# A change to a kernel

A Trainium2 kernel in Tile for eight cores. Each change is traced through the code before it is run; then its result is given, and at the end why.

## The inputs

From the reference program:

~~~python
D_MODEL = 2048
BATCH = 1
SEQ = 256
DEPTH = 1
D_MLSTM = D_MODEL // 2
N_MLSTM_HEADS = 4
DV_HEAD = D_MLSTM // N_MLSTM_HEADS
DQK_HEAD = DV_HEAD // 2
D_QK = N_MLSTM_HEADS * DQK_HEAD
MLSTM_CHUNK = 128
CONV_WIDTH = 4
D_GMLP = D_MODEL - D_MLSTM
N_GMLP_GROUPS = 8
GMLP_GROUP = D_GMLP // N_GMLP_GROUPS
SPATIAL_CHUNK = 128
D_FF = 5632
N_SUBLAYERS = 3
N_MOD = 3
EPS = 1e-6
D_IN = 2 * D_QK + 2 * D_MLSTM + 2 * N_MLSTM_HEADS + 2 * D_GMLP
SPLITS = tuple(np.cumsum([D_QK, D_QK, D_MLSTM, D_MLSTM, N_MLSTM_HEADS, N_MLSTM_HEADS, D_GMLP])[:].tolist())
kernel_name = "hymba_style_mlstm_gmlp_macaron_adaln"
_first_inputs = setup_float32
_narrow_inputs = setup_float32
~~~

The reference program's inputs, by name, type and shape, before any split over the cores:

~~~text
x: bfloat16 [1, 256, 2048]
c: bfloat16 [1, 2048]
w_ada: bfloat16 [1, 2048, 18432]
b_ada: bfloat16 [1, 18432]
g_pre: bfloat16 [1, 3, 2048]
g_post: bfloat16 [1, 3, 2048]
w_ff_gate: bfloat16 [1, 2, 2048, 5632]
w_ff_up: bfloat16 [1, 2, 2048, 5632]
w_ff_down: bfloat16 [1, 2, 5632, 2048]
w_in: bfloat16 [1, 2048, 5128]
conv_w: bfloat16 [1, 4, 1024]
conv_b: bfloat16 [1, 1024]
b_igate: bfloat16 [1, 4]
b_fgate: bfloat16 [1, 4]
g_mhnorm: bfloat16 [1, 4, 256]
gmlp_ln_g: bfloat16 [1, 1024]
gmlp_ln_b: bfloat16 [1, 1024]
w_spatial: bfloat16 [1, 8, 128, 128]
b_spatial: bfloat16 [1, 8, 128]
w_out: bfloat16 [1, 2048, 2048]
~~~

## The kernel

This version passes the check below.

~~~python
import numpy as np
from concourse import mybir
import concourse.bass as bass
BF = mybir.dt.bfloat16
F32 = mybir.dt.float32
AF = mybir.ActivationFunctionType
ALU = mybir.AluOpType
AX = mybir.AxisListType
CORE = ("core_a", "core_b", "hbm")
EPS = 1e-6
GRP = [list(range(8))]
LNEXP = "natural_log_exp_and_others"
GELU = "gelu_apprx_tanh_and_others"
SILU = "silu_and_others"
KSC = 0.25 * 128 ** -0.5
def input_shard_spec():
    return {
        "w_ada": (None, CORE, None),
        "c": (None, CORE),
        "w_ff_gate": (None, None, None, CORE),
        "w_ff_up": (None, None, None, CORE),
        "w_ff_down": (None, None, CORE, None),
        "w_spatial": (None, CORE, None, None),
        "b_spatial": (None, CORE, None),
        "gmlp_ln_g": (None, CORE),
        "gmlp_ln_b": (None, CORE),
        "g_mhnorm": (None, ("core_a", "core_b"), "hbm"),
        "b_igate": (None, ("core_a", "core_b")),
        "b_fgate": (None, ("core_a", "core_b")),
    }
def kernel(tc, ins, outs):
    nc = tc.nc
    with (
        tc.sbuf_pool(name="one", bufs=1) as one,
        tc.sbuf_pool(name="two", bufs=2) as two,
        tc.sbuf_pool(name="ada", bufs=12) as adap,
        tc.psum_pool(name="acc", bufs=3) as accp,
        tc.psum_pool(name="sm", bufs=2) as smp,
    ):
        Kernel(tc, nc, ins, outs, one, two, adap, accp, smp).run()
class Ordered:
    def __init__(self, tc, eng):
        self._tc, self._eng = tc, eng
    def __getattr__(self, name):
        f = getattr(self._eng, name)
        def call(*a, **k):
            return self._tc.keep_in_program_order(f(*a, **k))
        return call
class Engines:
    def __init__(self, tc):
        nc = tc.nc
        self.tensor, self.vector, self.scalar = (Ordered(tc, e) for e in (nc.tensor, nc.vector, nc.scalar))
        self.sync, self.gpsimd, self.inline_tensor = nc.sync, nc.gpsimd, nc.inline_tensor
class Kernel:
    def __init__(self, tc, nc, ins, outs, one, two, adap, accp, smp):
        self.tc, self.nc, self.ins, self.out = tc, Engines(tc), ins, outs[0]
        self.one, self.two, self.adap, self.accp, self.smp = one, two, adap, accp, smp
        self.loads = []
        self.pid = nc.sync.partition_id()
    def mm(self, *a, **k):
        return self.nc.tensor.matmul(*a, **k)
    def tr(self, *a, **k):
        return self.nc.tensor.transpose(*a, **k)
    def act(self, out, in_, func, **k):
        return self.nc.scalar.activation(out, in_, func, **k)
    def table(self, name):
        self.nc.scalar.preload_act_table_set(name)
    def newton_rstd(self, out, in_, scale, steps=3):
        nc = self.nc
        n = out.shape[1]
        I32 = mybir.dt.int32
        x = self.two.tile([128, n], F32, name="nwx", tag=f"nwx{n}")
        y = self.two.tile([128, n], F32, name="nwy", tag=f"nwy{n}")
        t = self.two.tile([128, n], F32, name="nwt", tag=f"nwt{n}")
        nc.vector.tensor_scalar(out=x[:], in0=in_, scalar1=scale, scalar2=EPS, op0=ALU.mult, op1=ALU.add)
        nc.vector.tensor_scalar(out=y[:].bitcast(I32), in0=x[:].bitcast(I32), scalar1=-0.5, scalar2=1597463007.0, op0=ALU.mult, op1=ALU.add)
        for i in range(steps):
            nc.vector.tensor_tensor(t[:], y[:], y[:], op=ALU.mult)
            nc.vector.scalar_tensor_tensor(t[:], t[:], -0.5, x[:], op0=ALU.mult, op1=ALU.mult)
            nc.vector.scalar_tensor_tensor(out if i == steps - 1 else y[:], t[:], 1.5, y[:], op0=ALU.add, op1=ALU.mult)
    def load(self, out, in_, depth=3):
        ins = self.nc.sync.dma_start(out=out, in_=in_)
        if depth and len(self.loads) >= depth:
            self.tc.add_manual_dep(
                ins.ins, self.loads[-depth].ins.name,
                mybir.DependencyInfo(mybir.DependencyClass.Sync, mybir.DependencyReason.DATA),
                reason="limit queued loads",
            )
        self.loads.append(ins)
        return ins
    def bank(self, half):
        return self.accp.tile([128, 512], F32, name=f"acc{half}", tag=f"acc{half}")
    def sm(self, dtype=F32):
        return self.smp.tile([128, 512 if dtype == F32 else 1024], dtype, name="sm", tag="sm")
    def exchange(self, dst, src, pattern, stream):
        with self.tc.collective(replica_groups=GRP, shared_outs=[dst], sems=1, stream=stream) as cc:
            (sem,) = cc.sems
            kind = "rearrange" if "(S p)" in pattern else "repeat"
            cc.remote_dma_broadcast_einops(dst, src, remote_sem=sem, **{kind: pattern})
            cc.wait_inc(sem, 16, acquire=[dst])
    def setup(self):
        nc, one, ins = self.nc, self.one, self.ins
        tab = np.zeros((128, 272), np.float32)
        tab[:, 0:128] = np.eye(128)
        tab[:, 128:256] = np.triu(np.ones((128, 128)))
        for i in range(128):
            tab[i, 256 + i % 16] = 1.0
        self.c_bf = one.tile([128, 2], BF, name="c_bf")
        nc.scalar.dma_start(out=self.c_bf[:], in_=ins["c"][0, :].rearrange("(p k) -> p k", k=2))
        self.ctab = one.tile([128, 272], F32, name="tab")
        nc.sync.dma_start(out=self.ctab[:], in_=nc.inline_tensor(tab, name="ctab")[:, :])
        self.identf = self.ctab[:, 0:128]
        self.U01 = self.ctab[:, 128:256]
        self.ident = one.tile([128, 128], BF, name="ident")
        nc.vector.tensor_copy(self.ident[:], self.ctab[:, 0:128])
        self.gsel = one.tile([128, 16], BF, name="gsel")
        nc.vector.tensor_copy(self.gsel[:], self.ctab[:, 256:272])
        self.ones = one.tile([128, 128], BF, name="ones")
        nc.vector.memset(self.ones[:], 1.0)
        self.eps = one.tile([128, 1], F32, name="eps")
        nc.vector.memset(self.eps[:], EPS)
        self.onec = one.tile([128, 1], F32, name="onec")
        nc.vector.memset(self.onec[:], 1.0)
        self.load_rows()
        self.silc = one.tile([128, 2], BF, name="silc")
        self.act(self.silc[:], self.c_bf[:], AF.Silu)
        self.wgu = one.tile([128, 16, 1408], BF, name="wgu")
        self.wd = one.tile([128, 6, 2048], BF, name="wd")
        nc.gpsimd.memset(self.wd[0:64, 0, :], 0.0)
        self.modT = one.tile([128, 144], F32, name="modT")
        self.der = {}
    def load_rows(self):
        nc, one, ins = self.nc, self.one, self.ins
        b = ins["b_ada"][0, :].rearrange("(q f) -> q f", f=128)
        self.rows1 = one.tile([128, 128], BF, name="rows1")
        nc.scalar.dma_start(out=self.rows1[:], in_=b[0:128, :])
        self.rows2 = one.tile([128, 128], BF, name="rows2")
        nc.scalar.dma_start(out=self.rows2[0:16, :], in_=b[128:144, :])
        nc.scalar.dma_start(out=self.rows2[16:64, :], in_=ins["g_pre"][0].rearrange("s (q f) -> (s q) f", f=128))
        nc.scalar.dma_start(out=self.rows2[64:112, :], in_=ins["g_post"][0].rearrange("s (q f) -> (s q) f", f=128))
    def rows_T(self):
        nc = self.nc
        ps = self.sm(BF)
        self.tr(ps[:, 0:128], self.rows1[:], self.ident[:])
        self.tr(ps[:, 128:240], self.rows2[0:112, :], self.ident[0:112, 0:112])
        self.bT = self.one.tile([128, 240], F32, name="bT")
        nc.vector.tensor_copy(self.bT[:], ps[:, 0:240])
    def ada_load(self, c0, n):
        tiles = []
        for i in range(2 * n):
            t = self.adap.tile([128, 2, 512], BF, name="wada", tag="wada")
            lo = c0 * 1024 + i * 512
            self.load(t[:], self.ins["w_ada"][0, :, lo:lo + 512].rearrange("(p k) c -> p k c", k=2), depth=4)
            tiles.append(t)
        return tiles
    def ada_mm(self, tiles, ps):
        for i, t in enumerate(tiles):
            for j in range(4):
                for k in range(2):
                    self.mm(ps[:, i * 4 + j:i * 4 + j + 1], lhsT=t[:, k, j * 128:(j + 1) * 128],
                                          rhs=self.silc[:, k:k + 1], start=k == 0, stop=k == 1)
    def ada_send(self, c0, n, ps):
        w = n * 8
        src = self.one.tile([128, w], F32, name=f"mods{c0}")
        self.nc.vector.tensor_copy(src[:], ps[:, 0:w])
        dst = self.one.tile([128, 8, w], F32, name=f"modr{c0}")
        self.exchange(dst[:], src[:], "R p f -> S p R f", "M")
        return dst
    def ada_fin(self, c0, n, dst):
        nc, w = self.nc, n * 8
        red = self.one.tile([128, w], F32, name=f"modq{c0}")
        nc.vector.tensor_reduce(red[:], dst[:].rearrange("p r f -> p f r"), axis=AX.X, op=ALU.add)
        nc.vector.tensor_tensor(self.modT[:, c0 * 8:c0 * 8 + w], red[:], self.bT[:, c0 * 8:c0 * 8 + w], op=ALU.add)
    def mods(self, m):
        return self.modT[:, m * 16:(m + 1) * 16]
    def derive_s(self, j):
        t = self.one.tile([128, 16], F32, name=f"s{j}")
        self.nc.vector.scalar_tensor_tensor(t[:], self.mods(j * 3 + 1), 1.0, self.bT[:, 144 + j * 16:160 + j * 16], op0=ALU.add, op1=ALU.mult)
        self.der["s", j] = t
        self.der["sh", j] = self.mods(j * 3)
    def derive_g(self, j, coef):
        t = self.one.tile([128, 16], F32, name=f"gg{j}")
        self.nc.vector.scalar_tensor_tensor(t[:], self.mods(j * 3 + 2), coef, self.bT[:, 192 + j * 16:208 + j * 16], op0=ALU.mult, op1=ALU.mult)
        self.der["gg", j] = t
    def rstd(self, out, in_, scale):
        p, n = out.shape[0], out.shape[1]
        t = self.two.tile([128, 16], F32, name="lnt", tag="lnt")
        self.act(t[:p, :n], in_, AF.Ln, bias=self.eps[:p, :], scale=scale)
        self.act(out, t[:p, :n], AF.Exp, scale=-0.5)
    def load_x(self, half):
        t = self.one.tile([128, 2048], BF, name=f"x{half}", tag=f"x{half}")
        self.load(t[:], self.ins["x"][0, half * 128:(half + 1) * 128, :])
        return t
    def load_res(self):
        t = self.one.tile([32, 2048], BF, name="xown", tag="wgv")
        for h in range(2):
            self.nc.sync.dma_start(out=t[h * 16:(h + 1) * 16, :], in_=self.ins["x"][0, bass.ds(self.pid * 16 + h * 128, 16), :])
        self.xown = t
    def res_T(self):
        nc = self.nc
        ps = self.sm(BF)
        for ft in range(16):
            self.tr(ps[:, ft * 32:(ft + 1) * 32], self.xown[:, ft * 128:(ft + 1) * 128], self.ident[0:32, 0:32])
        self.xres = []
        v = ps[:, 0:512].rearrange("p (f h r) -> p f h r", h=2, r=16)
        for h in range(2):
            t = self.two.tile([128, 16, 16], F32, name=f"xres{h}", tag=f"xres{h}")
            nc.vector.tensor_copy(t[:], v[:, :, h, :])
            self.xres.append(t)
    def h0_ss(self, half, x):
        junk = self.one.tile([128, 2048], BF, name="xn", tag=f"part{half}")
        ss = self.one.tile([128, 1], F32, name=f"ss{half}")
        self.nc.scalar.activation(junk[:], x[:], AF.Square, accum_out=ss[:])
        return ss
    def h0_xn(self, half, x, ss):
        r = self.one.tile([128, 1], F32, name=f"rs{half}")
        self.newton_rstd(r[:], ss[:], 1.0 / 2048)
        xn = self.one.tile([128, 2048], BF, name="xn", tag=f"part{half}")
        self.nc.vector.tensor_scalar(out=xn[:], in0=x[:], scalar1=r[:], scalar2=None, op0=ALU.mult)
        return xn
    def h0_T(self, half, xn):
        xps = []
        for g in range(2):
            ps = self.accp.tile([128, 1024], BF, name=f"acc{half}", tag=f"acc{half}")
            for i in range(8):
                ft = g * 8 + i
                self.tr(ps[:, i * 128:(i + 1) * 128], xn[:, ft * 128:(ft + 1) * 128], self.ident[:])
            xps.append(ps)
        return xps
    def h0_mod(self, half, xps):
        nc = self.nc
        hT = self.one.tile([128, 16, 128], BF, name=f"hT{half}", tag=f"hT{half}")
        s, sh = self.der["s", 0], self.der["sh", 0]
        for ft in range(16):
            src = xps[ft // 8][:, (ft % 8) * 128:(ft % 8 + 1) * 128]
            if ft % 2 == 0:
                nc.vector.tensor_scalar(out=hT[:, ft, :], in0=src, scalar1=s[:, ft:ft + 1], scalar2=sh[:, ft:ft + 1], op0=ALU.mult, op1=ALU.add)
            else:
                nc.scalar.activation(hT[:, ft, :], src, AF.Identity, bias=sh[:, ft:ft + 1], scale=s[:, ft:ft + 1])
        return lambda ft: hT[:, ft, :]
    def load_gu(self, idx, lo=0, hi=16, others=None):
        w = self.wgu
        for ft in range(lo, hi):
            for i, n in enumerate(("w_ff_gate", "w_ff_up")):
                self.load(w[:, ft, i * 704:(i + 1) * 704], self.ins[n][0, idx, ft * 128:(ft + 1) * 128, :], depth=5)
                if others is not None:
                    next(others, None)
        return w
    def load_down(self, idx):
        w = self.wd
        src = self.ins["w_ff_down"][0, idx]
        for j in range(6):
            p0 = 64 if j == 0 else 0
            r0 = 64 + 128 * (j - 1) if j else 0
            for n in range(2):
                self.load(w[p0:128, j, n * 1024:(n + 1) * 1024], src[r0:r0 + 128 - p0, n * 1024:(n + 1) * 1024], depth=4)
        return w
    def gu(self, half, w, hsl, res):
        nc = self.nc
        banks = [self.bank(half) for _ in range(3)]
        for ft in range(16):
            h = hsl(ft)
            for j in range(11):
                o = banks[j // 4][:, (j % 4) * 128:(j % 4 + 1) * 128]
                if len(h.shape) == 3:
                    o = o.rearrange("p (r c) -> p r c", r=8)
                self.mm(o, lhsT=w[:, ft, j * 128:(j + 1) * 128], rhs=h,
                                 start=(ft == 0 and j % 4 == 0), stop=ft == 15, skip_group_check=True)
            yield
        sg = self.two.tile([128, 6, 128], BF, name=f"sg{half}", tag="sg")
        aT = self.two.tile([128, 6, 128], BF, name=f"aT{half}", tag="aT")
        nc.gpsimd.memset(sg[0:64, 0, :], 0.0)
        b0 = banks[0][:].rearrange("p (j c) -> p j c", c=128)
        b1 = banks[1][:].rearrange("p (j c) -> p j c", c=128)
        b2 = banks[2][:].rearrange("p (j c) -> p j c", c=128)
        self.act(sg[64:128, 0:4, :], b0[0:64], AF.Silu)
        self.act(sg[0:64, 1:5, :], b0[64:128], AF.Silu)
        self.act(sg[64:128, 4:6, :], b1[0:64, 0:2], AF.Silu)
        self.act(sg[0:64, 5, :], b1[64:128, 0], AF.Silu)
        nc.vector.tensor_tensor(aT[:, 0:3, :], sg[:, 0:3, :], b1[:, 1:4], op=ALU.mult)
        nc.vector.tensor_tensor(aT[:, 3:6, :], sg[:, 3:6, :], b2[:, 0:3], op=ALU.mult)
        res.append(aT)
    def proj_out(self, half, lhs, rhs, nk):
        nc = self.nc
        part = self.one.tile([128, 2048], BF, name="part", tag=f"part{half}")
        for n in range(4):
            ps = self.bank(half)
            for k in range(nk):
                self.mm(ps[:], lhsT=lhs(k), rhs=rhs(k, n), start=k == 0, stop=k == nk - 1)
            if n % 2 == 0:
                nc.scalar.activation(part[:, n * 512:(n + 1) * 512], ps[:], AF.Copy)
            else:
                nc.vector.tensor_copy(part[:, n * 512:(n + 1) * 512], ps[:])
            yield
        recv = self.one.tile([128, 2048], BF, name="recv", tag=f"x{half}")
        self.exchange(recv[:], part[:], "R (S p) f -> S (R p) f", f"X{half}")
        self.recv[half] = recv
    def down(self, half, wd, aT):
        return self.proj_out(half, lambda k: aT[:, k, :], lambda k, n: wd[:, k, n * 512:(n + 1) * 512], 6)
    def norm(self, half, j):
        nc, two = self.nc, self.two
        recv = self.recv[half]
        ps = self.sm()
        yT = ps[:, 0:256].rearrange("p (f r) -> p f r", r=16)
        ps1, ps2 = self.bank(half), self.bank(half)
        for ft in range(16):
            self.mm(yT[:, ft, :], lhsT=recv[:, ft * 128:(ft + 1) * 128], rhs=self.gsel[:], start=True, stop=True)
        sq = two.tile([128, 16, 16], BF, name="sq", tag="sq")
        nc.scalar.activation(sq[:], yT, AF.Square)
        t = two.tile([128, 16, 16], F32, name="t", tag="nt")
        nc.vector.tensor_tensor(t[:], yT, self.bc(self.der["gg", j]), op=ALU.mult)
        yield
        for ft in range(16):
            self.mm(ps1[:, 0:16], lhsT=self.ones[:], rhs=sq[:, ft, :], start=ft == 0, stop=ft == 15)
        r1 = two.tile([128, 16], F32, name="r1", tag="r1")
        self.rstd(r1[:], ps1[:, 0:16], 1.0 / 2048)
        nc.vector.tensor_tensor(t[:], t[:], self.bcr(r1), op=ALU.mult)
        x1 = two.tile([128, 16, 16], F32, name=f"xres{half}", tag=f"xres{half}")
        if j == 2:
            x1 = two.tile([128, 16, 16], BF, name="xfin", tag="xfin")
        nc.vector.tensor_tensor(x1[:], t[:], self.xres[half][:], op=ALU.add)
        self.xres[half] = x1
        yield
        if j == 2:
            self.final(half, x1)
            return
        sq2 = two.tile([128, 16, 16], BF, name="sq", tag="sq")
        nc.scalar.activation(sq2[:], x1[:], AF.Square)
        u = two.tile([128, 16, 16], F32, name="u", tag="nt")
        nc.vector.tensor_tensor(u[:], x1[:], self.bc(self.der["s", j + 1]), op=ALU.mult)
        for ft in range(16):
            self.mm(ps2[:, 0:16], lhsT=self.ones[:], rhs=sq2[:, ft, :], start=ft == 0, stop=ft == 15)
        r2 = two.tile([128, 16], F32, name="r2", tag="r2")
        self.rstd(r2[:], ps2[:, 0:16], 1.0 / 2048)
        nc.vector.tensor_tensor(u[:], u[:], self.bcr(r2), op=ALU.mult)
        h = two.tile([128, 16, 16], BF, name="h", tag="h")
        nc.vector.tensor_tensor(h[:], u[:], self.bc(self.der["sh", j + 1]), op=ALU.add)
        hT = self.one.tile([128, 8, 256], BF, name=f"hT{half}", tag=f"hT{half}")
        self.exchange(hT[:], h[:].rearrange("p f r -> p (f r)"), "R p f -> S p R f", f"X{half}")
        self.hsl[half] = lambda ft: hT[:, :, ft * 16:(ft + 1) * 16]
        yield
    def bc(self, t):
        return t[:].unsqueeze(2).to_broadcast([128, 16, 16])
    def bcr(self, t):
        return t[:].unsqueeze(1).to_broadcast([128, 16, 16])
    def final(self, half, x1):
        nc = self.nc
        xr = self.one.tile([16, 2048], BF, name="xrow", tag=f"part{half}")
        for g in range(2):
            ps = self.sm(BF)
            for i in range(8):
                self.tr(ps[0:16, i * 128:(i + 1) * 128], x1[:, g * 8 + i, :], self.ident[:])
            if g == 0:
                nc.vector.tensor_copy(xr[:, 0:1024], ps[0:16, :])
            else:
                nc.scalar.activation(xr[:, 1024:2048], ps[0:16, :], AF.Copy)
        o = self.one.tile([128, 2048], BF, name="orow", tag=f"x{half}")
        self.exchange(o[:], xr[:], "R p f -> S (R p) f", f"X{half}")
        nc.sync.dma_start(out=self.out[0, half * 128:(half + 1) * 128, :], in_=o[:])
    def mixer_loads(self):
        nc, one, ins, pid = self.nc, self.one, self.ins, self.pid
        w = ins["w_in"]
        hd = pid // 2
        win = {}
        for name, off in (("q", hd * 128), ("k", hd * 128 + 512), ("v", pid * 128 + 1024), ("gv", pid * 128 + 4104),
                          ("o", pid * 128 + 2048), ("u", pid * 128 + 3080)):
            t = one.tile([128, 16, 128], BF, name=f"w{name}", tag=f"w{name}")
            for kh in range(2):
                self.load(t[:, kh * 8:(kh + 1) * 8, :], w[0, kh * 1024:(kh + 1) * 1024, bass.ds(off, 128)].rearrange("(k p) c -> p k c", p=128))
            win[name] = t
        self.win = win
    def mixer_params(self):
        nc, one, ins, pid = self.nc, self.one, self.ins, self.pid
        w = ins["w_in"]
        hd = pid // 2
        g = one.tile([128, 16, 8], BF, name="wgate")
        nc.sync.dma_start(out=g[:], in_= w[0, :, 3072:3080].rearrange("(k p) c -> p k c", p=128))
        yield
        self.wgate = g
        pm = np.zeros((8, 128, 24), np.float32)
        for r in range(8):
            pm[r, :, 0:8] = (np.arange(8) // 2 == r // 2) / 256.0
            pm[r, :, 8 + r // 2] = 1.0
        self.pm = one.tile([128, 24], F32, name="pm")
        nc.sync.dma_start(out=self.pm[:], in_=nc.inline_tensor(pm, name="pmtab")[bass.ds(pid, 1), :, :].rearrange("o p f -> (o p) f"))
        yield
        self.prow = one.tile([16, 128], BF, name="prow")
        for h in range(2):
            nc.sync.dma_start(out=self.prow[h * 4:h * 4 + 4, :], in_=ins["conv_w"][0, :, bass.ds(hd * 128 + h * 512, 128)])
            yield
            nc.sync.dma_start(out=self.prow[8 + h:9 + h, :], in_=ins["conv_b"][:, bass.ds(hd * 128 + h * 512, 128)])
            yield
        nc.sync.dma_start(out=self.prow[10:11, :], in_=ins["gmlp_ln_g"][:, :])
        yield
        nc.sync.dma_start(out=self.prow[11:12, :], in_=ins["g_mhnorm"][0])
        yield
        self.lnb = one.tile([128, 128], BF, name="lnb")
        nc.sync.dma_start(out=self.lnb[:], in_=ins["gmlp_ln_b"][0:1, :].to_broadcast([128, 128]))
        yield
        self.bsp = one.tile([1, 128], BF, name="bsp")
        nc.sync.dma_start(out=self.bsp[:], in_=ins["b_spatial"][0])
        yield
        self.wsp = one.tile([128, 128], BF, name="wsp")
        nc.sync.dma_start(out=self.wsp[:], in_=ins["w_spatial"][0, 0])
        yield
        self.gbias = one.tile([128, 2], BF, name="gbias")
        nc.sync.dma_start(out=self.gbias[:, 0:1], in_=ins["b_igate"][0:1, :].to_broadcast([128, 1]))
        yield
        nc.sync.dma_start(out=self.gbias[:, 1:2], in_=ins["b_fgate"][0:1, :].to_broadcast([128, 1]))
        yield
    def load_wout(self):
        self.wout = self.one.tile([128, 2, 2048], BF, name="wout")
        for h in range(2):
            self.load(self.wout[:, h, :], self.ins["w_out"][0, bass.ds(self.pid * 128 + h * 1024, 128), :])
    def mixer_prep(self):
        nc, one = self.nc, self.one
        gsel = one.tile([128, 2, 16], F32, name="gsel2")
        tmp = one.tile([128, 16, 4], F32, name="gtmp")
        gselb = one.tile([128, 2, 16], BF, name="gselb")
        for i in range(2):
            nc.vector.tensor_tensor(tmp[:], self.wgate[:, :, i * 4:i * 4 + 4], self.pm[:, 8:12].unsqueeze(1).to_broadcast([128, 16, 4]), op=ALU.mult)
            nc.vector.tensor_reduce(gsel[:, i, :], tmp[:], axis=AX.X, op=ALU.add)
        nc.vector.tensor_copy(gselb[:], gsel[:])
        self.gselb = gselb
        self.gb = one.tile([128, 2], F32, name="gb")
        nc.vector.tensor_copy(self.gb[:], self.gbias[:])
        ps = self.sm(BF)
        self.tr(ps[:, 0:12], self.prow[0:12, :], self.ident[0:12, 0:12])
        self.prT = one.tile([128, 16], F32, name="prT")
        nc.vector.tensor_copy(self.prT[:, 0:12], ps[:, 0:12])
        self.gmh = one.tile([128, 1], F32, name="gmh")
        nc.vector.tensor_scalar(out=self.gmh[:], in0=self.prT[:, 11:12], scalar1=0.5, scalar2=None, op0=ALU.mult)
        self.diag = one.tile([128, 10, 128], BF, name="diag")
        for i in range(10):
            nc.vector.tensor_scalar(out=self.diag[:, i, :], in0=self.ident[:], scalar1=self.prT[:, i:i + 1], scalar2=None, op0=ALU.mult)
        self.Usc = one.tile([128, 128], F32, name="Usc")
        nc.vector.tensor_scalar(out=self.Usc[:], in0=self.U01, scalar1=KSC, scalar2=None, op0=ALU.mult)
        self.tr(ps[:, 128:256], self.wsp[:], self.ident[:])
        self.WT = one.tile([128, 128], BF, name="WT")
        nc.vector.tensor_tensor(self.WT[:], ps[:, 128:256], self.U01, op=ALU.mult)
        ps2 = self.sm()
        self.mm(ps2[:, 0:128], lhsT=self.lnb[:], rhs=self.WT[:], start=True, stop=False)
        self.mm(ps2[:, 0:128], lhsT=self.ones[0:1, :], rhs=self.bsp[:], start=False, stop=True)
        self.Kc = one.tile([128, 128], F32, name="Kc")
        nc.vector.tensor_copy(self.Kc[:], ps2[:, 0:128])
        self.qk = [one.tile([128, 2, 131], BF, name=f"qk{h}") for h in range(2)]
        nc.vector.memset(self.qk[0][:, :, 0:3], 0.0)
        self.zero = one.tile([128, 1], F32, name="zero")
        nc.vector.memset(self.zero[:], 0.0)
        self.mprev = [self.zero, None]
        self.state = None
    def mix(self, half):
        nc, two, one = self.nc, self.two, self.one
        hsl = self.hsl[half]
        def T(name, dt=F32, n=128):
            return one.tile([128, n], dt, name=f"{name}{half}", tag=f"m_{name}{half if name in ('gu', 'og', 'gv') else ''}")
        def proj(bank, slot, w):
            o = bank[:, slot * 128:(slot + 1) * 128]
            for ft in range(16):
                lhsT = self.gselb[:, w, ft:ft + 1].to_broadcast([128, 128]) if isinstance(w, int) else w[:, ft, :]
                self.mm(o.rearrange("p (r c) -> p r c", r=8), lhsT=lhsT, rhs=hsl(ft),
                                 start=ft == 0, stop=ft == 15)
            return o
        b1, b2 = self.bank(half), self.bank(half)
        fg = proj(b1, 0, 1)
        ig = proj(b1, 1, 0)
        yield
        az = T("az")
        nc.scalar.activation(az[:], fg, AF.Abs, bias=self.gb[:, 1:2])
        self.act(az[:], az[:], AF.Exp, scale=-1.0)
        l1 = T("l1")
        self.act(l1[:], az[:], AF.Ln, bias=self.onec[:])
        mn = T("mn")
        nc.vector.tensor_scalar(out=mn[:], in0=fg, scalar1=self.gb[:, 1:2], scalar2=0.0, op0=ALU.add, op1=ALU.min)
        bcum = T("bcum")
        nc.vector.tensor_tensor_scan(bcum[:], mn[:], l1[:], 0.0, op0=ALU.add, op1=ALU.subtract)
        g = T("g")
        nc.vector.scalar_tensor_tensor(g[:], ig, self.gb[:, 0:1], bcum[:], op0=ALU.add, op1=ALU.subtract)
        mu = T("mu")
        nc.vector.tensor_tensor_scan(mu[:], g[:], g[:], self.mprev[half][:], op0=ALU.max, op1=ALU.max)
        gd = T("gd")
        gcol = T("gcol", n=1)
        nc.vector.tensor_tensor(gd[:], g[:], self.identf, op=ALU.mult)
        nc.vector.tensor_reduce(gcol[:], gd[:], axis=AX.X, op=ALU.add)
        qk = self.qk[half]
        if half == 1:
            nc.vector.tensor_copy(qk[:, :, 0:3], self.qk[0][:, :, 128:131])
        proj(b1, 2, self.win["q"])
        yield
        proj(b1, 3, self.win["k"])
        nc.vector.tensor_copy(qk[:, :, 3:131], b1[:, 256:512].rearrange("p (a c) -> p a c", a=2))
        P = T("P")
        nc.vector.tensor_scalar(out=P[:], in0=mu[:], scalar1=gcol[:], scalar2=0.0, op0=ALU.subtract, op1=ALU.max)
        self.act(P[:], P[:], AF.Exp, scale=-1.0)
        emt = T("emt")
        nc.vector.tensor_tensor(emt[:], bcum[:], mu[:], op=ALU.add)
        if half == 0:
            mp = one.tile([128, 1], F32, name="mprev1")
            nc.vector.tensor_copy(mp[:], emt[:, 127:128])
            self.mprev[1] = mp
            ecol = one.tile([128, 1], F32, name="ecol")
            nc.vector.tensor_copy(ecol[:], P[:, 127:128])
        else:
            isc = T("isc")
            self.act(isc[:], mu[:], AF.Exp, bias=self.mprev[1][:], scale=-1.0)
        self.act(emt[:], emt[:], AF.Exp, scale=-1.0)
        nc.vector.tensor_tensor(P[:], P[:], self.Usc[:], op=ALU.mult)
        self.table(GELU)
        yield
        v = proj(b2, 0, self.win["v"])
        vT = T("vT", BF)
        nc.scalar.activation(vT[:], v, AF.Copy)
        yield
        cv = self.sm()
        for i in range(2):
            for jj in range(4):
                self.mm(cv[:, i * 128:(i + 1) * 128], lhsT=self.diag[:, i * 4 + jj, :], rhs=qk[:, i, jj:jj + 128], start=jj == 0, stop=False)
            self.mm(cv[:, i * 128:(i + 1) * 128], lhsT=self.diag[:, 8 + i, :], rhs=self.ones[:], start=False, stop=True)
        th = T("th", n=256)
        self.act(th[:], cv[:, 0:256], AF.Tanh, scale=0.5)
        qkc = T("qkc", BF, n=256)
        nc.vector.scalar_tensor_tensor(qkc[:], th[:], 1.0, cv[:, 0:256], op0=ALU.add, op1=ALU.mult)
        qc, kc = qkc[:, 0:128], qkc[:, 128:256]
        gv = proj(b2, 1, self.win["gv"])
        gvT = T("gvT", BF)
        self.act(gvT[:], gv, AF.Gelu_apprx_tanh)
        yield
        o = proj(b2, 2, self.win["o"])
        og = T("og")
        self.act(og[:], o, AF.Tanh, scale=0.5)
        tp = self.sm(BF)
        self.tr(tp[:, 0:128], vT[:], self.ident[:])
        if half == 0:
            self.tr(tp[:, 256:384], kc, self.ident[:])
        self.tr(tp[:, 128:256], gvT[:], self.ident[:])
        b3 = self.bank(half)
        self.mm(b3[:, 0:128], lhsT=kc, rhs=qc, start=True, stop=True)
        vr = T("vr", BF)
        nc.vector.tensor_copy(vr[:], tp[:, 0:128])
        SP = T("SP", BF)
        nc.vector.tensor_tensor(SP[:], b3[:, 0:128], P[:], op=ALU.mult)
        if half == 0:
            kr = T("kr", BF)
            nc.vector.tensor_copy(kr[:], tp[:, 256:384])
            ve = T("ve", BF, n=256)
            nc.vector.tensor_scalar(out=ve[:, 0:128], in0=vr[:], scalar1=ecol[:], scalar2=None, op0=ALU.mult)
            nc.vector.tensor_scalar(out=ve[:, 128:256], in0=self.ones[:], scalar1=ecol[:], scalar2=None, op0=ALU.mult)
        else:
            qs = T("qs", BF)
            nc.vector.scalar_tensor_tensor(qs[:], isc[:], KSC, qc, op0=ALU.mult, op1=ALU.mult)
        gvr = T("gv", BF)
        nc.vector.tensor_copy(gvr[:], tp[:, 128:256])
        st = T("st", n=6)
        bn = T("bn", n=6)
        mv = T("mv", n=2)
        nc.vector.bn_stats(bn[:], gvr[:])
        nc.vector.bn_aggr(mv[:], bn[:])
        nc.vector.tensor_scalar(out=st[:, 0:1], in0=mv[:, 0:1], scalar1=0.125, scalar2=None, op0=ALU.mult)
        nc.vector.scalar_tensor_tensor(st[:, 1:2], mv[:, 0:1], mv[:, 0:1], mv[:, 1:2], op0=ALU.mult, op1=ALU.add)
        nc.vector.tensor_scalar(out=st[:, 1:2], in0=st[:, 1:2], scalar1=0.125, scalar2=None, op0=ALU.mult)
        yield
        u = proj(b2, 3, self.win["u"])
        gu = T("gu")
        self.act(gu[:], u, AF.Gelu_apprx_tanh)
        last = half == 0
        self.mm(b3[:, 256:384], lhsT=self.ones[:], rhs=SP[:], start=True, stop=last)
        if half == 1:
            self.mm(b3[:, 256:384], lhsT=self.state[:, 128:256], rhs=qs[:], start=False, stop=True)
        self.mm(b3[:, 128:256], lhsT=vr[:], rhs=SP[:], start=True, stop=last)
        if half == 1:
            self.mm(b3[:, 128:256], lhsT=self.state[:, 0:128], rhs=qs[:], start=False, stop=True)
        if half == 0:
            stp = self.sm()
            self.mm(stp[:, 0:256], lhsT=kr[:], rhs=ve[:], start=True, stop=True)
            self.state = one.tile([128, 256], BF, name="state")
            nc.scalar.activation(self.state[:], stp[:, 0:256], AF.Copy)
        D = T("D")
        nc.scalar.activation(D[:], b3[:, 256:384], AF.Abs)
        nc.vector.tensor_tensor(D[:], D[:], emt[:], op=ALU.max)
        nc.vector.reciprocal(D[:], D[:])
        hm = T("hm")
        nc.vector.tensor_tensor(hm[:], b3[:, 128:256], D[:], op=ALU.mult)
        hsq = T("hsq", BF)
        nc.vector.tensor_tensor(hsq[:], hm[:], hm[:], op=ALU.mult)
        yield
        self.mm(b3[:, 384:385], lhsT=hsq[:], rhs=self.ones[:, 0:1], start=True, stop=True)
        nc.vector.tensor_scalar(out=st[:, 2:6], in0=self.pm[:, 8:12], scalar1=b3[:, 384:385], scalar2=1.0 / 256, op0=ALU.mult, op1=ALU.mult)
        sr = T("sr", n=48)
        srv = sr[:].rearrange("p (r f) -> p r f", f=6)
        self.exchange(srv, st[:], "R p f -> S p R f", f"S{half}")
        nc.vector.scalar_tensor_tensor(hm[:], og[:], 1.0, hm[:], op0=ALU.add, op1=ALU.mult)
        nc.vector.tensor_scalar(out=hm[:], in0=hm[:], scalar1=self.gmh[:], scalar2=None, op0=ALU.mult)
        yield
        agg = T("agg", n=6)
        nc.vector.tensor_reduce(agg[:], srv.rearrange("p r f -> p f r"), axis=AX.X, op=ALU.add)
        mean = agg[:, 0:1]
        rr = T("rr", n=2)
        nc.vector.scalar_tensor_tensor(rr[:, 0:1], mean, mean, agg[:, 1:2], op0=ALU.mult, op1=ALU.subtract, reverse1=True)
        hj = T("hj", n=4)
        nc.vector.scalar_tensor_tensor(hj[:], agg[:, 2:6], 1.0, self.pm[:, 8:12], op0=ALU.mult, op1=ALU.mult, accum_out=rr[:, 1:2])
        rs = T("rs", n=2)
        self.newton_rstd(rs[:], rr[:], 1.0, steps=2)
        vn = T("vn", BF)
        nc.vector.tensor_scalar(out=vn[:], in0=gvr[:], scalar1=mean, scalar2=rs[:, 0:1], op0=ALU.subtract, op1=ALU.mult)
        rb = T("rb")
        nc.scalar.activation(rb[:], self.identf, AF.Copy, scale=rs[:, 1:2])
        b4 = self.bank(half)
        self.mm(b4[:, 0:128], lhsT=vn[:], rhs=self.WT[:], start=True, stop=True)
        self.mm(b4[:, 128:256], lhsT=self.onesf[:], rhs=rb[:], start=True, stop=True)
        hz = one.tile([128, 2, 128], BF, name=f"hz{half}")
        nc.vector.tensor_tensor(hz[:, 0, :], hm[:], b4[:, 128:256], op=ALU.mult)
        z = T("z")
        nc.vector.scalar_tensor_tensor(z[:], b4[:, 0:128], self.prT[:, 10:11], self.Kc[:], op0=ALU.mult, op1=ALU.add)
        nc.vector.tensor_tensor(hz[:, 1, :], z[:], gu[:], op=ALU.mult)
        self.hz[half] = hz
        yield
    def outproj(self, half):
        hz = self.hz[half]
        return self.proj_out(half, lambda k: hz[:, k, :], lambda k, n: self.wout[:, k, n * 512:(n + 1) * 512], 2)
    def run(self):
        nc = self.nc
        self.recv, self.hsl, self.hz = [None, None], [None, None], [None, None]
        go = lambda g: [None for _ in g]
        step = lambda g, n=1: [next(g) for _ in range(n)]
        self.setup()
        self.onesf = self.one.tile([128, 128], F32, name="onesf")
        nc.vector.memset(self.onesf[:], 1.0)
        xA = self.load_x(0)
        a0 = self.ada_load(0, 2)
        xB = self.load_x(1)
        a0 += self.ada_load(2, 2)
        wgu, wd = self.wgu, self.wd
        self.load_gu(0, 0, 4)
        self.load_res()
        self.load_gu(0, 4, 16, others=self.mixer_params())
        self.load_down(0)
        a1 = self.ada_load(4, 6)
        self.mixer_loads()
        self.load_wout()
        ps0 = self.sm()
        ssA = self.h0_ss(0, xA)
        self.ada_mm(a0[:4], ps0)
        xnA = self.h0_xn(0, xA, ssA)
        ssB = self.h0_ss(1, xB)
        self.rows_T()
        xpA = self.h0_T(0, xnA)
        xnB = self.h0_xn(1, xB, ssB)
        self.ada_mm(a0[4:], ps0[:, 16:])
        m0 = self.ada_send(0, 4, ps0)
        xpB = self.h0_T(1, xnB)
        self.ada_fin(0, 4, m0)
        self.derive_s(0)
        hA = self.h0_mod(0, xpA)
        hB = self.h0_mod(1, xpB)
        aA, aB = [], []
        gA, gB = self.gu(0, wgu, hA, aA), self.gu(1, wgu, hB, aB)
        for ft in range(16):
            next(gA)
            if ft >= 4 and ft % 3:
                next(gB)
            if ft == 8:
                self.res_T()
        go(gA)
        step(gB, 5)
        go(self.down(0, wd, aA[0]))
        go(gB)
        self.table(LNEXP)
        ps1 = self.sm()
        self.ada_mm(a1, ps1)
        m1 = self.ada_send(4, 6, ps1)
        self.mixer_prep()
        dB = self.down(1, wd, aB[0])
        step(dB, 3)
        self.ada_fin(4, 6, m1)
        self.derive_g(0, 0.5)
        self.derive_s(1)
        go(dB)
        a2 = self.ada_load(10, 6)
        self.load_gu(1)
        self.load_down(1)
        a3 = self.ada_load(16, 2)
        go(self.norm(0, 0))
        go(self.norm(1, 0))
        mA, mB = self.mix(0), self.mix(1)
        step(mA, 7)
        self.table(LNEXP)
        step(mB)
        step(mA)
        step(mB, 5)
        step(mA)
        ps2 = self.sm()
        self.ada_mm(a2, ps2)
        m2 = self.ada_send(10, 6, ps2)
        step(mB)
        self.table(LNEXP)
        go(self.outproj(0))
        step(mB)
        self.ada_fin(10, 6, m2)
        self.derive_g(1, 1.0)
        self.derive_s(2)
        go(self.norm(0, 1))
        step(mB)
        go(self.outproj(1))
        aA, aB = [], []
        gA = self.gu(0, wgu, self.hsl[0], aA)
        nB = self.norm(1, 1)
        for ft in range(16):
            next(gA)
            if ft in (7, 9, 11):
                next(nB)
        go(nB)
        self.table(SILU)
        go(gA)
        gB = self.gu(1, wgu, self.hsl[1], aB)
        step(gB, 12)
        ps3 = self.sm()
        self.ada_mm(a3, ps3)
        m3 = self.ada_send(16, 2, ps3)
        step(gB, 4)
        go(gB)
        self.table(LNEXP)
        go(self.down(0, wd, aA[0]))
        self.ada_fin(16, 2, m3)
        self.derive_g(2, 0.5)
        dB = self.down(1, wd, aB[0])
        step(dB, 3)
        go(self.norm(0, 2))
        go(dB)
        go(self.norm(1, 2))
~~~

## The check

Each version is built for the chip and then run in the instruction-level simulator with its race detector on. The run must end, and the outputs must be finite and agree with the reference within bounds. A version can fail by a data race, a semaphore race, a deadlock, NaN or inf, wrong values, a read of memory that it has not written, or a refusal by the build. The simulator fills memory that was never written with NaN and refuses most reads of bytes that still belong to an earlier tile. Tile gives a tile its slot at its first write; tiles of one tag take their slots in the order in which the code first writes them, while other ready work may be reordered; a deadlock over slots is found when the kernel is built.

## Change 1, to the kernel above

~~~diff
--- before.py
+++ after.py
@@ -90,6 +90,8 @@
         return ins
     def bank(self, half):
         return self.accp.tile([128, 512], F32, name=f"acc{half}", tag=f"acc{half}")
+    def bank_bf(self, half):
+        return self.accp.tile([128, 1024], BF, name=f"acc{half}", tag=f"acc{half}")
     def sm(self, dtype=F32):
         return self.smp.tile([128, 512 if dtype == F32 else 1024], dtype, name="sm", tag="sm")
     def exchange(self, dst, src, pattern, stream):
@@ -138,9 +140,8 @@
         nc.scalar.dma_start(out=self.rows2[0:16, :], in_=b[128:144, :])
         nc.scalar.dma_start(out=self.rows2[16:64, :], in_=ins["g_pre"][0].rearrange("s (q f) -> (s q) f", f=128))
         nc.scalar.dma_start(out=self.rows2[64:112, :], in_=ins["g_post"][0].rearrange("s (q f) -> (s q) f", f=128))
-    def rows_T(self):
+    def rows_T(self, ps):
         nc = self.nc
-        ps = self.sm(BF)
         self.tr(ps[:, 0:128], self.rows1[:], self.ident[:])
         self.tr(ps[:, 128:240], self.rows2[0:112, :], self.ident[0:112, 0:112])
         self.bT = self.one.tile([128, 240], F32, name="bT")
@@ -162,7 +163,7 @@
     def ada_send(self, c0, n, ps):
         w = n * 8
         src = self.one.tile([128, w], F32, name=f"mods{c0}")
-        self.nc.vector.tensor_copy(src[:], ps[:, 0:w])
+        self.nc.scalar.activation(src[:], ps[:, 0:w], AF.Copy)
         dst = self.one.tile([128, 8, w], F32, name=f"modr{c0}")
         self.exchange(dst[:], src[:], "R p f -> S p R f", "M")
         return dst
@@ -218,21 +219,16 @@
         xn = self.one.tile([128, 2048], BF, name="xn", tag=f"part{half}")
         self.nc.vector.tensor_scalar(out=xn[:], in0=x[:], scalar1=r[:], scalar2=None, op0=ALU.mult)
         return xn
-    def h0_T(self, half, xn):
-        xps = []
-        for g in range(2):
-            ps = self.accp.tile([128, 1024], BF, name=f"acc{half}", tag=f"acc{half}")
-            for i in range(8):
-                ft = g * 8 + i
-                self.tr(ps[:, i * 128:(i + 1) * 128], xn[:, ft * 128:(ft + 1) * 128], self.ident[:])
-            xps.append(ps)
-        return xps
+    def h0_T(self, banks, xn):
+        for ft in range(16):
+            self.tr(banks[ft % 2][:, (ft // 2) * 128:(ft // 2 + 1) * 128], xn[:, ft * 128:(ft + 1) * 128], self.ident[:])
+        return banks
     def h0_mod(self, half, xps):
         nc = self.nc
         hT = self.one.tile([128, 16, 128], BF, name=f"hT{half}", tag=f"hT{half}")
         s, sh = self.der["s", 0], self.der["sh", 0]
         for ft in range(16):
-            src = xps[ft // 8][:, (ft % 8) * 128:(ft % 8 + 1) * 128]
+            src = xps[ft % 2][:, (ft // 2) * 128:(ft // 2 + 1) * 128]
             if ft % 2 == 0:
                 nc.vector.tensor_scalar(out=hT[:, ft, :], in0=src, scalar1=s[:, ft:ft + 1], scalar2=sh[:, ft:ft + 1], op0=ALU.mult, op1=ALU.add)
             else:
@@ -240,9 +236,10 @@
         return lambda ft: hT[:, ft, :]
     def load_gu(self, idx, lo=0, hi=16, others=None):
         w = self.wgu
-        for ft in range(lo, hi):
+        for ft in range(lo, hi, 2):
             for i, n in enumerate(("w_ff_gate", "w_ff_up")):
-                self.load(w[:, ft, i * 704:(i + 1) * 704], self.ins[n][0, idx, ft * 128:(ft + 1) * 128, :], depth=5)
+                self.load(w[:, ft:ft + 2, i * 704:(i + 1) * 704],
+                          self.ins[n][0, idx, ft * 128:(ft + 2) * 128, :].rearrange("(k p) c -> p k c", p=128), depth=3)
                 if others is not None:
                     next(others, None)
         return w
@@ -438,6 +435,7 @@
         self.tr(ps[:, 128:256], self.wsp[:], self.ident[:])
         self.WT = one.tile([128, 128], BF, name="WT")
         nc.vector.tensor_tensor(self.WT[:], ps[:, 128:256], self.U01, op=ALU.mult)
+        yield
         ps2 = self.sm()
         self.mm(ps2[:, 0:128], lhsT=self.lnb[:], rhs=self.WT[:], start=True, stop=False)
         self.mm(ps2[:, 0:128], lhsT=self.ones[0:1, :], rhs=self.bsp[:], start=False, stop=True)
@@ -449,6 +447,7 @@
         nc.vector.memset(self.zero[:], 0.0)
         self.mprev = [self.zero, None]
         self.state = None
+        yield
     def mix(self, half):
         nc, two, one = self.nc, self.two, self.one
         hsl = self.hsl[half]
@@ -461,10 +460,9 @@
                 self.mm(o.rearrange("p (r c) -> p r c", r=8), lhsT=lhsT, rhs=hsl(ft),
                                  start=ft == 0, stop=ft == 15)
             return o
-        b1, b2 = self.bank(half), self.bank(half)
+        b1 = self.bank(half)
         fg = proj(b1, 0, 1)
         ig = proj(b1, 1, 0)
-        yield
         az = T("az")
         nc.scalar.activation(az[:], fg, AF.Abs, bias=self.gb[:, 1:2])
         self.act(az[:], az[:], AF.Exp, scale=-1.0)
@@ -482,13 +480,15 @@
         gcol = T("gcol", n=1)
         nc.vector.tensor_tensor(gd[:], g[:], self.identf, op=ALU.mult)
         nc.vector.tensor_reduce(gcol[:], gd[:], axis=AX.X, op=ALU.add)
+        yield
         qk = self.qk[half]
         if half == 1:
             nc.vector.tensor_copy(qk[:, :, 0:3], self.qk[0][:, :, 128:131])
-        proj(b1, 2, self.win["q"])
-        yield
-        proj(b1, 3, self.win["k"])
-        nc.vector.tensor_copy(qk[:, :, 3:131], b1[:, 256:512].rearrange("p (a c) -> p a c", a=2))
+        b2 = self.bank(half)
+        proj(b2, 0, self.win["q"])
+        yield
+        proj(b2, 1, self.win["k"])
+        nc.vector.tensor_copy(qk[:, :, 3:131], b2[:, 0:256].rearrange("p (a c) -> p a c", a=2))
         P = T("P")
         nc.vector.tensor_scalar(out=P[:], in0=mu[:], scalar1=gcol[:], scalar2=0.0, op0=ALU.subtract, op1=ALU.max)
         self.act(P[:], P[:], AF.Exp, scale=-1.0)
@@ -507,7 +507,9 @@
         nc.vector.tensor_tensor(P[:], P[:], self.Usc[:], op=ALU.mult)
         self.table(GELU)
         yield
+        b2 = self.bank(half)
         v = proj(b2, 0, self.win["v"])
+        gv = proj(b2, 1, self.win["gv"])
         vT = T("vT", BF)
         nc.scalar.activation(vT[:], v, AF.Copy)
         yield
@@ -521,13 +523,11 @@
         qkc = T("qkc", BF, n=256)
         nc.vector.scalar_tensor_tensor(qkc[:], th[:], 1.0, cv[:, 0:256], op0=ALU.add, op1=ALU.mult)
         qc, kc = qkc[:, 0:128], qkc[:, 128:256]
-        gv = proj(b2, 1, self.win["gv"])
         gvT = T("gvT", BF)
         self.act(gvT[:], gv, AF.Gelu_apprx_tanh)
         yield
-        o = proj(b2, 2, self.win["o"])
-        og = T("og")
-        self.act(og[:], o, AF.Tanh, scale=0.5)
+        b2 = self.bank(half)
+        o = proj(b2, 0, self.win["o"])
         tp = self.sm(BF)
         self.tr(tp[:, 0:128], vT[:], self.ident[:])
         if half == 0:
@@ -559,7 +559,9 @@
         nc.vector.scalar_tensor_tensor(st[:, 1:2], mv[:, 0:1], mv[:, 0:1], mv[:, 1:2], op0=ALU.mult, op1=ALU.add)
         nc.vector.tensor_scalar(out=st[:, 1:2], in0=st[:, 1:2], scalar1=0.125, scalar2=None, op0=ALU.mult)
         yield
-        u = proj(b2, 3, self.win["u"])
+        u = proj(b2, 1, self.win["u"])
+        og = T("og")
+        self.act(og[:], o, AF.Tanh, scale=0.5)
         gu = T("gu")
         self.act(gu[:], u, AF.Gelu_apprx_tanh)
         last = half == 0
@@ -632,34 +634,39 @@
         wgu, wd = self.wgu, self.wd
         self.load_gu(0, 0, 4)
         self.load_res()
-        self.load_gu(0, 4, 16, others=self.mixer_params())
+        prm = self.mixer_params()
+        self.load_gu(0, 4, 16, others=prm)
+        go(prm)
         self.load_down(0)
         a1 = self.ada_load(4, 6)
         self.mixer_loads()
         self.load_wout()
-        ps0 = self.sm()
+        ps0 = self.bank(0)
         ssA = self.h0_ss(0, xA)
         self.ada_mm(a0[:4], ps0)
         xnA = self.h0_xn(0, xA, ssA)
         ssB = self.h0_ss(1, xB)
-        self.rows_T()
-        xpA = self.h0_T(0, xnA)
+        self.rows_T(self.bank_bf(0))
+        xpA = self.h0_T([self.bank_bf(1), self.bank_bf(1)], xnA)
         xnB = self.h0_xn(1, xB, ssB)
         self.ada_mm(a0[4:], ps0[:, 16:])
         m0 = self.ada_send(0, 4, ps0)
-        xpB = self.h0_T(1, xnB)
+        xpB = self.h0_T([self.sm(BF), self.sm(BF)], xnB)
         self.ada_fin(0, 4, m0)
         self.derive_s(0)
         hA = self.h0_mod(0, xpA)
         hB = self.h0_mod(1, xpB)
         aA, aB = [], []
         gA, gB = self.gu(0, wgu, hA, aA), self.gu(1, wgu, hB, aB)
+        prep = self.mixer_prep()
         for ft in range(16):
             next(gA)
             if ft >= 4 and ft % 3:
                 next(gB)
             if ft == 8:
                 self.res_T()
+            if ft in (11, 14):
+                next(prep)
         go(gA)
         step(gB, 5)
         go(self.down(0, wd, aA[0]))
@@ -668,7 +675,6 @@
         ps1 = self.sm()
         self.ada_mm(a1, ps1)
         m1 = self.ada_send(4, 6, ps1)
-        self.mixer_prep()
         dB = self.down(1, wd, aB[0])
         step(dB, 3)
         self.ada_fin(4, 6, m1)
~~~

### Trace

1. Hunks in order.
 - `bank_bf` is added: a [128, 1024] bf16 tile, 2048 B per partition, under tags acc0/acc1.
 - `rows_T` takes its PSUM tile as an argument.
 - `ada_send` evacuates by `scalar.activation(..., AF.Copy)`.
 - `h0_T` and `h0_mod` place ft in bank ft % 2, slot ft // 2.
 - `load_gu` loads ft pairs at depth 3.
 - `mixer_prep` becomes a generator with two yields.
 - `mix`: the first yield moves below `gcol`. q/k, v/gv and o/u each get their own `b2`. `gv` is projected earlier, `og` evaluated later.
 - `run`: `go(prm)` is added, PSUM tags change for ps0, rows and xp, and prep is stepped at ft 11 and 14. The old `self.mixer_prep()` call goes.

2. PSUM total. `accp` has bufs=3 with tags acc0 and acc1, six banks; `smp` has two. No tag is new, so eight banks are still used.

3. Does the start-up stall over slots? In acc0, `ps0 = self.bank(0)` takes slot 1 and the rows tile slot 2. Then `gu(0)` first writes banks at j = 0, 4, 8 of ft 0: slot 3, then the two released ones. The rows tile is released by the `bT` vector copy, ps0 by the `ada_send` copy. Both are issued before `gu` and need only earlier PE work. In acc1, xpA takes two slots; `gu(1)` takes the third and waits for `h0_mod(0)`, also earlier. In sm, xpB takes both slots, and `res_T` at ft 8 waits for `h0_mod(1)`, issued before the loop. Every wait points backwards in program order, so no cycle forms.

4. Accumulation bits. `ada_mm` runs k = 0 then k = 1 on one column consecutively, so a later start clears only bits of finished columns. `gu` reuses banks that held bf16 transposes. Its start at ft 0, j % 4 == 0 writes 128 partitions, and the Trainium skill's PSUM page says such a first matmul clears the bits of the whole 2 KiB bank on the quadrants written. Stale bits do not reach the sums.

5. Do the `h0_T` indices agree with `h0_mod`? ft 0 goes to bank 0 columns 0:128; ft 7 to bank 1 columns 384:512; ft 15 to bank 1 columns 896:1024. `h0_mod` reads `xps[ft % 2][:, (ft // 2) * 128:...]`, identical. Vector now reads only bank 0 and Scalar only bank 1. Each transpose is a unit-step run of 128 bf16, starting at a multiple of 256 B, so the paired writes land whole.

6. `ada_send` on Scalar: PSUM fp32 to SBUF fp32, legal. Scalar order is Square A, Square B, Copy, then `h0_mod`; the copy waits on `ada_mm`, which precedes it on PE. The later sends for m1, m2 and m3 follow their `ada_mm` likewise. `AF.Copy` is among the filler functions in every table set. Closed.

7. `load_gu`, first trip ft = 0: destination `w[:, 0:2, 0:704]` is [128, 2, 704]; source rows 0:256 under "(k p) c -> p k c" give p, k, c with k = 0 for rows 0:128, matching ft = 0. Middle ft = 8 covers 1024:1280; last ft = 14 covers rows 1792:2048. Column offset 704 fills the up half. The destination's partition axis is dim 0; the k step stays inside the row. At depth 3 `self.loads[-3]` is always an earlier load.

8. Are all parameters still loaded? `mixer_params` yields once each for wgate and pm, four times in the h loop, then for ln_g, g_mhnorm, lnb, bsp, wsp and twice for gbias: 13. `load_gu(0, 4, 16)` makes 6 × 2 = 12 `next` calls, which would leave the b_fgate column of gbias unloaded. `go(prm)` drains it. Closed by that line.

9. Does `mixer_prep` finish? The `next` at ft 11 runs to the yield after WT, and the one at 14 through Kc, qk, zero, `mprev` and `state` to the last yield. Neither raises StopIteration. Everything precedes `mix`.

10. Could prep hang by moving ahead of loads? Its vector copy of gbias and its PE transposes wait for parameter DMAs written before `load_down`. `wgv` shares its slot with xown, so the gv load waits for `res_T`, which is at ft 8, before prep on PE. No parameter load depends on `wgv`. sm goes xpB, `res_T`, prep ps, ps2, ps1; each is released by an earlier vector operation.

11. `mix` bank traffic: b1 (fg, ig), b2 q/k, b2 v/gv, b2 o/u, b3, b4 over three slots. The fourth, o/u, reuses b1's slot, freed by Abs, `mn` and `g` in step 1. b3 takes q/k's, freed by the `qk` copy in step 3. b4 takes v/gv's, freed by `vT` and `gvT`. All readers are issued before the reuser's first write on PE. The copy reads `b2[:, 0:256]`, slots 0 and 1, where q and k are written.

12. `o` is read only after `u = proj(b2, 1, ...)` starts a group in the same bank. Does that damage o? Start clears bits, not data, and o's group had stopped. Bank-level tracking orders the Scalar read after PE. `gv` remains a view of the earlier tile after `b2` is rebound.

13. Does the moved yield break the interleaving? There are still nine yields, so the steps in `run` align. Step 1 of mB now writes az, l1, mn, bcum, g, mu, gd and gcol, whose slots are shared with half 0. mA has had seven steps; its last readers of mu, bcum and gcol are in step 3. `self.mprev[half][:]` for half 1 is set at mA's step 3, before mB begins. `table(LNEXP)` precedes `step(mB)`, so Ln and Exp have their set. `og` is written in step 7 and read in step 8, under a per-half tag.

14. Shared st and hm: mA's step 8 sends st before `step(mB, 5)` writes it; mA's step 9 reads hm before mB's step 7. Unchanged in order.

15. Weighing: no fault is found. The riskiest new access is the fgate bias read by the earlier prep, closed by `go(prm)`. Next is the acc slot rotation in `mix`, closed by releases issued before each reuse. SBUF gains no tile. The forecast is that the version passes.

Verdict before the run: it passes the check (chance of passing: 90 in 100).

### Result

The version passed the check.

## Why change 1 passed

A near version read memory that it had not written, or went out of bounds:

~~~text
concourse.bass_interp.WorkerFailure: Worker process crashed during simulation: 1 (exit code 1), 2 (exit code 1), 3 (exit code 1), 4 (exit code 1), 5 (exit code 1), 6 (exit code 1), 7 (exit code 1), 8 (exit code 1)
Worker 1 raised RuntimeError: Attempt to read data for sbuf tensor gbias_195 (id: 37) accessed memory that's partially uninitialized
(The other workers' errors are in this exception's `raised`, and on stderr.)
~~~

From that version to this one:

~~~diff
--- before.py
+++ after.py
@@ -635,5 +635,7 @@
         self.load_gu(0, 0, 4)
         self.load_res()
-        self.load_gu(0, 4, 16, others=self.mixer_params())
+        prm = self.mixer_params()
+        self.load_gu(0, 4, 16, others=prm)
+        go(prm)
         self.load_down(0)
         a1 = self.ada_load(4, 6)
~~~

The change could most easily have broken at the parameter loads. `mixer_params` issues its DMAs only as its generator is advanced, and it has 13 yields: two for `wgate` and `pm`, four in the `h` loop, seven for the rest. `load_gu` advances it with `next(others, None)`. The passing kernel ran `for ft in range(lo, hi)` with two calls per trip, 24 calls for `load_gu(0, 4, 16, ...)`, which exhausted it. The new loop steps by 2: six trips, 12 calls. The twelfth stops after the `b_igate` load, so the DMA into `self.gbias[:, 1:2]` is not yet issued.

`go(prm)` advances the generator to its end, so column 1 is written before `mixer_prep` copies `self.gbias[:]` into `self.gb`.

The near version differs only in this hunk and has no `go(prm)`. Its message, "sbuf tensor gbias_195" with "partially uninitialized", fits one of two columns missing; it names no reading instruction, but that `tensor_copy` is the only line that reads `gbias`. The deciding rule, that a Python generator runs no further than it is advanced, comes from the code; the check refuses a `tensor_copy`'s read of unwritten memory, as here.

The trace in hindsight. Step 8 decided it: its 13 yields against 12 calls recount correctly, and it names the `b_fgate` column that the near version's message bears out. One clause of step 10 is false: it has every `sm` tile released by a vector operation, but the second bank of `xpB` holds the odd ft, which only `nc.scalar.activation` reads in `h0_mod`, as step 5 itself says of that layout. Those Scalar reads are also issued before the loop, so the step's conclusion stands. The pass settles, for the simulator, the slot rotation of step 11 and the moved yield of step 13; recounting gives nine yields in `mix` before and after, and nine steps each for mA and mB in `run`. It settles nothing about a chip.

To carry over. When a loop that also advances a generator of loads is given fewer trips, count its `next` calls against the generator's yields and find the line that drains the rest before the first read of the last buffer.
